# A change to a kernel

A Trainium2 kernel in raw Bass. Each change is traced through the code before it is run; then its result is given, and at the end why.

## The inputs

From the reference program:

~~~python
D_MODEL = 1024
BATCH = 1
SEQ = 512
DEPTH = 1
CHUNK = 64
Q_BLOCK = 128
N_MEM = 256
MIX_WIDTH = D_MODEL
FOX_WIDTH = MIX_WIDTH // 2
HGRN_WIDTH = MIX_WIDTH - FOX_WIDTH
FOX_HEAD_DIM = 64
FOX_HEADS = FOX_WIDTH // FOX_HEAD_DIM
HGRN_KEY_DIM = 128
HGRN_HEADS = HGRN_WIDTH // HGRN_KEY_DIM
HGRN_VAL_DIM = HGRN_WIDTH // HGRN_HEADS
X_HEADS = 4
X_HEAD_DIM = D_MODEL // X_HEADS
D_FF = 4 * D_MODEL
EPS = 1e-6
SPLITS = (FOX_WIDTH, FOX_WIDTH, FOX_WIDTH, FOX_HEADS, HGRN_WIDTH, HGRN_WIDTH, HGRN_WIDTH, HGRN_WIDTH)
IN_COLS = sum(SPLITS)
CONV_CH = D_MODEL
CONV_K = 31
D_INNER = 2 * D_MODEL
HEAD_DIM = 64
N_HEADS = D_INNER // HEAD_DIM
N_GROUPS = 8
HEADS_PER_GROUP = N_HEADS // N_GROUPS
D_STATE = 128
SSM_CONV_K = 4
XBC_CH = D_INNER + 2 * N_GROUPS * D_STATE
FFN_HIDDEN = ((8 * D_MODEL // 3 + 255) // 256) * 256
RMS_EPS = 1e-6
LN_EPS = 1e-5
OFF_Z = 2 * CONV_CH
OFF_XBC = OFF_Z + D_INNER
OFF_DT = OFF_XBC + XBC_CH
OFF_GATE = OFF_DT + N_HEADS
def setup_inputs(seed=0):
    out = dict(first_inputs(seed))
    for name, value in second_inputs(seed + 1).items():
        if name != "x":
            out[name + "_2"] = value
    return out
def setup_inputs(seed=0):
    import zlib
    import numpy as np
    out = dict(_drawn_inputs(seed))
    spreads = {}
    factors = {'hgrn_lb_logits': 7.492,
     'hgrn_norm_g': 4.696,
     'norm_x_g': 8.0,
     'norm_mem_g': 8.0,
     'gate_b_2': 8.0,
     'glu_b_2': 5.726,
     'conv_dw_b_2': 3.191,
     'conv_ln_b_2': 6.3,
     'conv_pw_b_2': 3.911,
     'ssm_conv_b_2': 2.914,
     'norm_ff_g': 8.0}
    for name, (base, spread) in spreads.items():
        noise = np.random.default_rng([zlib.crc32(name.encode()), seed]).standard_normal(out[name].shape)
        drawn = base * np.exp(spread * noise) if base else spread * noise
        out[name] = jnp.asarray(drawn.astype(out[name].dtype))
    for name, factor in factors.items():
        out[name] = (out[name] * factor).astype(out[name].dtype)
    return out
~~~

## The kernel

This version passes the check below. Parts that the changes do not touch are left out, as marked.

~~~python
from contextlib import ExitStack
import concourse.bass as bass
from concourse import mybir
import numpy as np
P = 128
S = 512
D = 1024
KT = D // P
TT = S // P
NMEM = 256
MT = NMEM // P
EPS = 1e-6
# ... lines 13 to 15 left out
HG = 4
# ... lines 17 to 26 left out
NSH = GROUPS * HPG
FF2 = 2816
F2T = FF2 // P
CHUNK2 = [8, 8, 6]
STRIP = KT * P
# ... lines 32 to 39 left out
def stream():
    at, out = {}, []
    def add(name, items):
        at[name] = len(out)
# ... lines 44 to 73 left out
AT, STREAM = stream()
NS = len(STREAM)
# ... lines 76 to 91 left out
def constants():
# ... lines 93 to 106 left out
    c[:, COFF["eps"]:COFF["eps"] + 3] = [[EPS, LN_EPS, EPS * EPS]]
# ... lines 108 to 118 left out
def strips_done(fills, lead=0):
    done, k = {-1: list(range(lead // KT))}, lead
    for s, n in enumerate(fills):
        done[s] = list(range(k // KT, (k + n) // KT))
        k += n
    return done
FOX_DONE = strips_done([n for f in FILLS for n in f])
MEM_DONE = strips_done(MEM_FILLS, sum(MEM_LEAD.values()))
DIRECT = list(range(4)) + [AT["mem"] + m for m in range(0, 2 * KT, 2)]
# ... lines 128 to 133 stand in the diff
def lows(j):
    return sum(n % 4 == j % 4 for n in range(j + 1) if n not in SUBBED)
def direct_turn(j):
    return sum(d % 4 == j % 4 for d in DIRECT if d <= j)
def block_kernel(nc, xT, memT, weights, weights6, vectors, consts, scratch, spill, outT):
    with ExitStack() as ctx:
        def sb(name, shape, dt=F32):
            return ctx.enter_context(nc.sbuf_tensor(name, shape, dt))
        sems = {}
        def sem(name):
            if name not in sems:
                sems[name] = ctx.enter_context(nc.semaphore(name))
            return sems[name]
# ... lines 147 to 149 left out
        NRAW = 2
        raw = [sb(f"raw{s}", [P, STRIP]) for s in range(NRAW)]
        wh = [sb(f"wh{s}", [P, STRIP], F32R) for s in range(4)]
        with ExitStack() as low_views:
            wl = [low_views.enter_context(nc.sbuf_tensor(f"wl{s}", [P, STRIP], F32R)) for s in range(4)]
# ... lines 155 to 161 left out
        ssum = sb("ssum", [P, S])
        std = sb("std", [P, S])
        sq = sb("sq", [P, 2, S])
        xt = sb("xt", [P, 2, S])
        small = sb("small", [P, 256])
        with nc.sbuf_tensor("arena_r", [P, ARENA], F32R) as arena_r:
            pass
        arena = sb("arena", [P, ARENA])
        with nc.sbuf_tensor("XBh", [P, KT * S], F32R) as xbh, nc.sbuf_tensor("XBl", [P, KT * S], F32R) as xbl:
            XB = (xbh, xbl)
        early = sb("early", [P, 2 * KT * S])
# ... lines 173 to 182 left out
        bank = [ctx.enter_context(nc.psum_tensor(f"bank{s}", [P, S], F32)) for s in range(4)]
        work = [ctx.enter_context(nc.psum_tensor(f"work{s}", [P, S], F32)) for s in range(4)]
        def V(name, t=0, n=1):
            return vec[:, VOFF[name] + t:VOFF[name] + t + n]
        def C(name, t=0):
            return cst[:, COFF[name] + t * P:COFF[name] + (t + 1) * P]
        ones, ident, tri = C("ones"), C("ident"), C("tri")
        reset = cst[:, COFF["reset"]:COFF["reset"] + S]
        def tile(a, n, w=S):
            if isinstance(n, int):
                return a[:, n * S:n * S + w]
            return a[:, bass.ds(n * S, w)]
        def blocks(a):
            return a.rearrange("p (a b) -> p a b", b=P)
        at = [0]
# ... lines 198 to 203 left out
        at = [0]
# ... lines 205 to 211 left out
        at = [r1]
        memk = carve(arena, at, KT * NMEM)
        at = [r1 + 2 * HG * S]
        memv = carve(arena, at, MT, D)
        at = [0]
        xqf, xP = carve(arena, at, KT * S), carve(arena, at, 4, NMEM)
        at = [r1 + HG * S]
# ... lines 219 to 221 left out
        at = [0]
# ... lines 223 to 234 left out
        gates = [lev[:, 0:S], lev[:, S:2 * S], acs, rstd[:, :], zs2[:, 0, 0, :], zs2[:, 0, 1, :],
                 xt[:, 0, :], xt[:, 1, :]]
        fsq, fsum = Mm, cbm
        dts, cols = carve(arena, at, TT, NSH), carve(arena, at, TT, NSH)
        at = [r5]
        acc = carve(arena, at, KT * S)
        mu, rs2 = carve(arena, at, S), carve(arena, at, S)
# ... lines 242 to 248 left out
        s_gq, s_gg, s_nr = small[:, 228:236], small[:, 236:244], small[:, 244:248]
        dl = small[:, 68 + 3 * NSH:68 + 5 * NSH].rearrange("p (c h) -> p c h", c=2)
        raw_ready = [sem(f"raw_ready{s}") for s in range(NRAW)]
        raw_free, strip_done = [sem(f"raw_free{s}") for s in range(NRAW)], sem("strip_done")
        w_lo = [sem(f"w_lo{s}") for s in range(4)]
        w_in, w_rounded, w_sub = {s: sem(f"w_in{s}") for s in range(4)}, sem("w_rounded"), sem("w_sub")
        bank_free = [sem(f"bank_free{s}") for s in range(4)]
        wk_done = [sem(f"wk_done{s}") for s in range(4)]
        wk_free = [sem(f"wk_free{s}") for s in range(4)]
        x_ready, h_upd, sq_done, ssum_rdy = sem("x_ready"), sem("h_upd"), sem("sq_done"), sem("ssum_rdy")
        loaded, const_rdy, hi_done = sem("loaded"), sem("const_rdy"), sem("hi_done")
        HI = {n: KT * k for k, n in enumerate(["in", "mem", "w_out", "xo", "pre", "conv", "mix", "ffn"])}
        XN, SQN, NORM = {}, {}, {}
        nx = nsq = nn = 0
        for name, tiles, sqs, norms in [
            ("in", KT, KT, 1), ("mem", KT, 0, 1), ("rec", 4, 0, 0), ("fox", 4, 0, 0), ("w_out", KT, KT, 1),
# ... lines 265 to 271 stand in the diff
        uses, used = {}, [0] * 4
        def wait_full(eng, key):
            b, n = uses[key]
            eng.wait_ge(wk_done[b], n + 1)
            return work[b]
        def free(ins, key):
            ins.then_inc(wk_free[uses[key][0]], 1)
        def wait_read(eng, key):
            b, n = uses[key]
            eng.wait_ge(wk_free[b], n + 1)
        block = ctx.enter_context(nc.Block())
        @block.tensor
        def _(pe):
            mm, turn = nc.tensor.matmul, nc.tensor.transpose
            def low_ready(j, i=None, per=4):
                if j in SUBBED:
                    pe.wait_ge(w_sub, SUBBED.index(j) + 1)
                else:
                    pe.wait_ge(w_lo[j % 4], val(16 * lows(j), i, 4 * per))
            def strip(j, X, kts=range(KT), xn=None, i=None, per=4, w=S):
                s = j % 4
                low_ready(j, i, per)
                if j >= 4 or i is not None:
                    pe.wait_ge(bank_free[s], val(j // 4, i, per // 4))
                for n, k in enumerate(kts):
                    if xn is not None:
                        pe.wait_ge(x_ready, val(xn[n] + 1, i, KT))
                    hi, lo = wh[s][:, k * P:(k + 1) * P], wl[s][:, k * P:(k + 1) * P]
                    mm(bank[s][:, 0:w], hi, tile(X[0], k, w), start=(n == 0), stop=False)
                    mm(bank[s][:, 0:w], hi, tile(X[1], k, w), start=False, stop=False)
                    last = mm(bank[s][:, 0:w], lo, tile(X[0], k, w), start=False, stop=(n == len(kts) - 1))
                last.then_inc(strip_done, 1)
            def strip_part(j, X, kts, first=False, last=False, xn=None):
                b = j % 4
                if first:
                    low_ready(j)
                    pe.wait_ge(bank_free[b], j // 4)
                for n, k in enumerate(kts):
                    if xn is not None:
                        pe.wait_ge(x_ready, xn[k] + 1)
                    hi, lo = wh[b][:, k * P:(k + 1) * P], wl[b][:, k * P:(k + 1) * P]
                    mm(bank[b][:, :], hi, tile(X[0], k), start=(first and n == 0), stop=False)
                    mm(bank[b][:, :], hi, tile(X[1], k), start=False, stop=False)
                    ins = mm(bank[b][:, :], lo, tile(X[0], k), start=False, stop=(last and n == len(kts) - 1))
                if last:
                    ins.then_inc(strip_done, 1)
            def strips_abreast(j, count, X, xn):
                for n in range(j, j + count):
                    low_ready(n)
                    pe.wait_ge(bank_free[n % 4], n // 4)
                for k in range(KT):
                    pe.wait_ge(x_ready, xn[k] + 1)
                    for s in [n % 4 for n in range(j, j + count)]:
                        hi, lo = wh[s][:, k * P:(k + 1) * P], wl[s][:, k * P:(k + 1) * P]
# ... lines 326 to 328 left out
                        if k == KT - 1:
                            last.then_inc(strip_done, 1)
            def tiles_from(name, n=KT):
                return [XN[name] + k for k in range(n)]
            def work_bank(key, b):
                uses[key] = (b, used[b])
                if used[b]:
                    pe.wait_ge(wk_free[b], used[b])
                used[b] += 1
                return work[b]
            def norm(k, b=3):
                w = work_bank(("norm", k), b)
                pe.wait_ge(ssum_rdy, k + 1)
                mm(w[:, :], ones, ssum[:, :], start=True, stop=True).then_inc(wk_done[b], 1)
            def norm_cols(k, done=None, total=None, between=None):
                w = work_bank(("norm", k), 3)
                pe.wait_ge(ssum_rdy, k + 1)
                parts = [(total or ssum)] + ([] if done is None else [sq[:, 1, :]])
                for n, part in enumerate(parts):
                    if n:
                        if between:
                            between()
                        pe.wait_ge(sq_done, done)
                    for c in range(TT):
                        last = mm(w[:, c:c + 1], part[:, c * P:(c + 1) * P], ones[:, 0:1], start=(n + c == 0),
                                  stop=(n == len(parts) - 1 and c == TT - 1))
                last.then_inc(wk_done[3], 1)
            def norm_spread(k, n, b=2):
                w = work_bank(("spread", k), b)
                pe.wait_ge(sem("n_rr"), n)
                for c in range(TT):
                    last = mm(w[:, c * P:(c + 1) * P], s_nr[:, c:c + 1].broadcast_to([P, P]), ident, start=True, stop=True)
                last.then_inc(wk_done[b], 1)
            def turn_tile(key, b, src, n=TT):
# ... lines 363 to 365 left out
                last.then_inc(wk_done[b], 1)
# ... lines 367 to 369 left out
            def thin_strip(j):
                s = j % 4
                pe.wait_ge(sem("thin"), 1)
                pe.wait_ge(bank_free[s], j // 4)
# ... lines 374 to 389 left out
            def fill(name, n, xn=None, w=S):
                for _ in range(n):
# ... lines 392 to 400 left out
                    hi, lo = wh[b][:, k * P:(k + 1) * P], wl[b][:, k * P:(k + 1) * P]
# ... lines 402 to 548 left out
            def x_out(k):
# ... lines 550 to 555 left out
                for c in range(MT):
                    hi, lo = [v[:, c, k * P:(k + 1) * P] for v in (memvh, memvl)]
# ... lines 558 to 574 left out
                    turn_tile(("xt", u - 1), 2, xP[:, (u - 1) % 4, :], MT)
# ... lines 576 to 611 left out
            def last_rows():
                w = work_bank("aend", 3)
                wait_read(pe, "dacs")
                mm(w[:, 0:3 * NSH], ident[:, P - 1:P].broadcast_to([P, P]), cols[:, 0:3, :].rearrange("p c h -> p (c h)"),
                   start=True, stop=True).then_inc(wk_done[3], 1)
            def group_turns(g):
# ... lines 618 to 626 left out
                last.then_inc(wk_done[3], 1)
                turn_tile(("x", g, 1), 1, x[1])
            def group_states(g):
                wait_read(pe, ("b", g))
                pe.wait_ge(sem("g_xde"), g + 1)
                for q in range(2):
# ... lines 633 to 636 left out
                    last.then_inc(wk_done[q], 1)
            def pair_out(g, q):
# ... lines 639 to 652 left out
                last.then_inc(wk_done[q], 1)
            def group_sums(g):
# ... lines 655 to 658 left out
                last.then_inc(wk_done[3], 1)
            def group_spread(g):
# ... lines 661 to 665 left out
                last.then_inc(wk_done[3], 1)
# ... lines 667 to 694 left out
            for n in range(KT):
                strip(AT["ssmout1"] + n, XB, xn=tiles_from("y1") if n == 0 else None)
                if n == 2:
                    norm(NORM["conv"])
                if n == 6:
                    norm(NORM["conv"] + 1)
            for n in range(KT):
                strip(AT["gconv"] + n, XA)
            for n in range(KT):
                strip(AT["pw"] + n, XB, xn=tiles_from("conv") if n == 0 else None)
            for n in range(KT):
                strip(AT["w_out2"] + n, XA, xn=tiles_from("mix") if n == 0 else None)
                if n == 0:
                    norm_spread(NORM["pre"], 2, 1)
            norm_cols(NORM["post"], SQN["post"] + KT)
            norm_spread(NORM["post"], 3)
            for c, nt in enumerate(CHUNK2):
                if c == 0:
                    strips_abreast(AT["gu0"], 3, XA, tiles_from("ffn"))
                    strip_part(AT["gu0"] + 3, XA, range(2), first=True)
                    norm_cols(NORM["ffn"])
                    strip_part(AT["gu0"] + 3, XA, range(2, 5))
                    norm_spread(NORM["ffn"], 4)
                    strip_part(AT["gu0"] + 3, XA, range(5, KT), last=True)
                    for n in range(4, 2 * nt):
                        strip(AT["gu0"] + n, XA)
                else:
# ... lines 722 to 744 stand in the diff
                sp.dma_start(wraw[j][:, :], weights[j]).then_inc(w_in[j], 16)
            def load_input(q):
                sp.dma_start(h[:, q * 2 * S:(q + 1) * 2 * S], xT[:, q * 2 * S:(q + 1) * 2 * S])\
                    .then_inc(sem(f"h_in{q}"), 16)
            sp.dma_start(vec[:, :], vectors).then_inc(sem("vec_loaded"), 16)
            load_first(0)
            load_input(0)
            load_input(1)
            load_first(1)
# ... lines 754 to 756 left out
            sp.dma_start(cst[:, :], consts).then_inc(loaded, 16)
            load_first(3)
            def load(j):
                a = staged_before(j)
                if a > 1:
                    sp.wait_ge(raw_free[a % 2], a // 2)
                w = weights[j] if j < NS_FULL else weights6[j - NS_FULL]
                sp.dma_start(raw[a % 2][:, 0:w.shape[1]], w).then_inc(raw_ready[a % 2], 16)
            def load_direct(j):
                sp.wait_ge(strip_done, j - 3)
                sp.dma_start(wraw[j % 4][:, :], weights[j]).then_inc(w_in[j % 4], 16)
# ... lines 768 to 774 left out
                load_direct(d)
            for j in range(n, first):
                load(j)
            a = staged_before(first)
            with sp.Fori(0, (NS_FULL - first) // 2) as i:
                for u in range(2):
                    sp.wait_ge(raw_free[u], i + a // 2)
                    sp.dma_start(raw[u][:, :], weights[bass.ds(i * 2 + (first + u), 1), :, :].rearrange("a p n -> (a p) n"))\
                        .then_inc(raw_ready[u], 16)
# ... lines 784 to 790 stand in the diff
                else:
# ... lines 792 to 797 stand in the diff
                w = weights[j] if j < NS_FULL else weights6[j - NS_FULL]
                a = staged_before(j)
                pool.wait_ge(raw_free[a % 2], a // 2 + 1)
                pool.dma_start(wl[j % 4][:, 0:w.shape[1]], w, accum_op=ALU.add).then_inc(w_lo[j % 4], 16)
# ... lines 802 to 807 stand in the diff
            ROUND_AT = {(AT["mem"] - 1 if d == AT["mem"] + 2 else d - 2): d for d in DIRECT[4:]}
            def high(j, i=None, per=4):
                a = staged_before(j)
                act.wait_ge(raw_ready[a % 2], val(16 * (a // 2 + 1), i, 8 * per))
                if j in LOCAL:
                    act_(wh[j % 4][:, :], raw[a % 2][:, :], ACT.Copy).then_inc(w_rounded, 1)
                    return
                act_(wh[j % 4][:, :], raw[a % 2][:, :], ACT.Copy)
                act_(wl[j % 4][:, :], raw[a % 2][:, :], ACT.Copy, scale=-1.0).then_inc(raw_free[a % 2], 1)
            def round_direct(j):
                act.wait_ge(w_in[j % 4], 16 * direct_turn(j))
                act_(wh[j % 4][:, :], wraw[j % 4][:, :], ACT.Copy).then_inc(w_rounded, 1)
            def step(j, i=None, per=4, last=False):
                if j + 4 < NS and not last and j + 4 not in DIRECT:
                    act.wait_ge(strip_done, val(j + 1, i, per))
# ... lines 823 to 825 left out
            def square(src, t, k, w=S):
                act.wait_ge(h_upd, k + 1)
                act_(sq[:, t % 2, 0:w], src, ACT.Square).then_inc(sq_done, 1)
            def high_tile(src, g, t, k, w=S):
                act.wait_ge(h_upd, k + 1)
                act_(tile(XA[0], t, w), src, ACT.Identity, scale=g).then_inc(hi_done, 1)
                act_(sq[:, t % 2, 0:w], src, ACT.Square).then_inc(sq_done, 1)
            def root(k, b=3, scale=1.0 / D, eps=EPS, dst=std, w=S):
                ps = wait_full(act, ("norm", k))
                free(act_(dst[:, 0:w], ps[:, 0:w], ACT.Sqrt, bias=eps_ap(eps), scale=scale), ("norm", k))
            def root_cols(k, eps=EPS):
                ps = wait_full(act, ("norm", k))
                free(act_(s_nr, ps[:, 0:TT], ACT.Sqrt, bias=eps_ap(eps), scale=1.0 / D), ("norm", k))
            def root_table():
                act_(s_tmp[:, 24:25], s_tmp[:, 24:25], ACT.Sqrt)
            def eps_ap(e):
                return cst[:, COFF["eps"] + EPS_AT[e]:COFF["eps"] + EPS_AT[e] + 1]
            def in_high(t):
                if t % 2 == 0:
                    act.wait_ge(sem(f"h_in{t // 2}"), 16)
                act_(tile(XA[0], t), tile(h, t), ACT.Identity, scale=V("mix_g", t)).then_inc(hi_done, 1)
# ... lines 847 to 855 left out
            for half in range(2):
                for t in range(4 * half, 4 * half + 4):
                    act_(in_sq[t], tile(h, t), ACT.Square).then_inc(sq_done, 1)
# ... lines 859 to 861 left out
            act_(neg_bf[:, :], C("neg"), ACT.Copy).then_inc(const_rdy, 1)
# ... lines 863 to 874 left out
            for n in range(3 * HG + 1):
                step(AT["hgrn"] + n)
                t = n % 4
                if n < 4:
                    act.wait_ge(sem("hg_raw"), n + 1)
                    act_(tile(hb, t), tile(hkk, t), ACT.Sigmoid)
                    act_(tile(hkk, t), tile(hkk, t), ACT.Sigmoid, scale=-1.0).then_inc(sem("hg_sig"), 1)
# ... lines 882 to 884 left out
                elif n == 8:
                    act.wait_ge(sem("f_abs"), 1)
                    act_(fa[0:FH, :], fa[0:FH, :], ACT.Exp, scale=-1.0).then_inc(sem("f_exp"), 1)
# ... lines 888 to 1068 left out
            act.wait_ge(sem("n_rr"), 1)
# ... lines 1070 to 1092 left out
            def spread(n):
# ... lines 1094 to 1096 left out
                    .then_inc(sem("spread"), 16)
            def leave(ins, j):
                ins.then_inc(bank_free[j % 4], 1)
            def group_in(g, k):
                j = AT["ssd", g, k]
                late = (g, k) in SPREAD_FIRST
# ... lines 1103 to 1134 left out
            def exps(g, q):
                n, hd = 2 * g + q, 4 * g + 2 * q
                act.wait_ge(sem("spread"), 16 * (n + 1))
                for hh in range(2):
                    for c in range(TT):
                        act_(Mm[:, hh, c * P:(c + 1) * P], Ab[:, hh, c * P:(c + 1) * P], ACT.Relu, scale=-1.0,
                             bias=cols[:, c, hd + hh:hd + hh + 1])
# ... lines 1142 to 1149 left out
            def y_square(g, q):
                act.wait_ge(sem("g_y"), 2 * g + q + 1)
                ins = act_(sq[:, q, :], zs2[:, g % 2, q, :], ACT.Square)
# ... lines 1153 to 1167 left out
            for g in range(-1, GROUPS):
                for k in range(6):
# ... lines 1170 to 1176 left out
                    if g + 1 < GROUPS:
                        group_in(g + 1, k)
                        for t in OUT0_AT.get((g + 1, k), []):
                            j = AT["out0", t]
                            step(j)
                            act.wait_ge(strip_done, j + 1)
# ... lines 1183 to 1207 left out
            act.dma_start(acc.rearrange("p (a b) -> p a b", a=KT), spill).then_inc(sem("acc_in"), 16)
# ... lines 1209 to 1212 left out
            for n in range(KT):
                step(AT["ssmout1"] + n)
                if n == 2:
                    ps = wait_full(act, ("norm", NORM["conv"]))
# ... lines 1217 to 1225 left out
            for t in range(KT):
                if t % 4 == 0:
                    step(AT["gconv"] + t // 4)
                act.wait_ge(strip_done, AT["ssmout1"] + KT)
# ... lines 1230 to 1234 left out
            for t in range(KT):
                step(AT["pw"] + t)
                act.wait_ge(sem("mixed"), t + 1)
                act_(tile(XA[0], t), tile(acc, t), ACT.Copy).then_inc(hi_done, 1)
            for n in range(KT):
# ... lines 1240 to 1244 left out
                act.wait_ge(strip_done, j + 1)
                if n == 0:
                    act.wait_ge(x_ready, XN["mix"] + KT)
                act.wait_ge(h_upd, SQN["post"] + n + 1)
                act_(sq[:, n % 2, :], bank[j % 4][:, :], ACT.Square).then_inc(sq_done, 1)
                leave(act_(cv(n), bank[j % 4][:, :], ACT.Copy), j)
            act.drain().then_inc(sem("post_in"), 1)
            root_cols(NORM["post"])
            step(AT["w_out2"] + KT - 1)
            for n in range(KT):
                act.wait_ge(h_upd, SQN["ffn"] + n + 1)
                act_(tile(XA[0], n), tile(h, n), ACT.Identity, scale=V("ffn_g", n)).then_inc(hi_done, 1)
                act_(tile(acc, n), tile(h, n), ACT.Square).then_inc(sq_done, 1)
            for n in range(2):
                step(AT["gu0"] + n)
            root_cols(NORM["ffn"])
            def act_gate(c, k, u, i=None):
                if i is not None or c or u > 1:
                    step(AT[f"gu{c}"] + u, i)
                if u % 2 == 0:
                    n = (0 if i is None else i * 2) + (k + u // 2 + 1)
                    act.wait_ge(sem("ff_g"), n)
                    act_(sq[:, u // 2 % 2, :], xt[:, u // 2 % 2, :], ACT.Sigmoid).then_inc(sem("ff_s"), 1)
            k = 0
            for c, nt in enumerate(CHUNK2):
                turns = nt // 2
                if c == 0:
                    for u in range(2 * nt):
                        act_gate(0, 0, u)
                else:
                    with act.Fori(0, turns) as i:
                        for u in range(4):
# ... lines 1277 to 1292 stand in the diff
            TTop, STT, TS = nc.vector.tensor_tensor, nc.vector.scalar_tensor_tensor, nc.vector.tensor_scalar
            copy = nc.vector.tensor_copy
            def taken(j, i=None, per=4):
                dve.wait_ge(strip_done, val(j + 1, i, per))
                return bank[j % 4]
            def leave(ins, j):
                ins.then_inc(bank_free[j % 4], 1)
            def sub_direct(j):
                if j in DIRECT:
                    dve.wait_ge(w_rounded, SUBBED.index(j) + 1)
                    TTop(wl[j % 4][:, :], wraw[j % 4][:, :], wh[j % 4][:, :].bitcast(F32), ALU.subtract).then_inc(w_sub, 1)
            def sub_local(j):
                if j in LOCAL:
                    a = staged_before(j)
                    dve.wait_ge(w_rounded, SUBBED.index(j) + 1)
                    TTop(wl[j % 4][:, :], raw[a % 2][:, :], wh[j % 4][:, :].bitcast(F32), ALU.subtract).then_inc(w_sub, 1)
# ... lines 1309 to 1313 left out
            def sum_square(t, k, w=S):
                dve.wait_ge(sq_done, k + 1)
                if t == 0:
                    copy(ssum[:, 0:w], sq[:, 0, 0:w])
                else:
                    TTop(ssum[:, 0:w], ssum[:, 0:w], sq[:, t % 2, 0:w], ALU.add)
                dve.drain()
# ... lines 1321 to 1325 left out
            def invert(k, dst, w=S):
                dve.drain().then_inc(ssum_rdy, 1)
                wait_read(dve, ("norm", k))
                nc.vector.reciprocal(dst[:, 0:w], std[:, 0:w])
                dve.drain()
            def cols_recip(k):
                wait_read(dve, ("norm", k))
                nc.vector.reciprocal(s_nr, s_nr)
                dve.drain().then_inc(sem("n_rr"), 1)
            def residual(n, name, j, g=None, sums=True):
                ps = taken(j)
                leave(TTop(tile(h, n), tile(h, n), ps[:, :], ALU.add), j)
                dve.drain().then_inc(h_upd, 1)
# ... lines 1339 to 1348 left out
            def in_sum(t):
                dve.wait_ge(sq_done, SQN["in"] + t + 1)
# ... lines 1351 to 1368 left out
            dve.drain().then_inc(h_upd, KT)
            dve.drain().then_inc(ssum_rdy, 1)
# ... lines 1371 to 1377 left out
            wait_read(dve, ("norm", NORM["in"]))
            nc.vector.reciprocal(rstd[:, :], std[:, :])
            dve.drain()
            def fox_in(n):
# ... lines 1382 to 1384 left out
                if name == "fv":
                    dve.wait_ge(wk_done[2] if t >= 2 else wk_done[t % 2], uses[("fv", t - 2) if t >= 2 else ("gi", t + 2)][1] + 1)
# ... lines 1387 to 1460 left out
            def nearest(t, l):
                half = 1 << (l - 1)
                def halves(a, k):
                    return a.rearrange("p (n c) -> p n c", c=2 * half)[:, :, k * half:(k + 1) * half]
# ... lines 1465 to 1506 left out
            for n in range(3 * HG + 1):
# ... lines 1508 to 1543 left out
                elif n == 6:
                    thin = AT["hgrn"] + n + 2
                    dve.wait_ge(w_lo[thin % 4], 16 * lows(thin))
                    hi, lo = [a[thin % 4].rearrange("p (k n) -> p k n", k=KT) for a in (wh, wl)]
# ... lines 1548 to 1761 left out
            for t in range(KT):
                ins = STT(xt[:, t % 2, :], tile(h, t), s_gg[:, t:t + 1], r[:, :], ALU.mult, ALU.mult)
# ... lines 1764 to 1855 left out
            def states(g, q):
                ps = wait_full(dve, ("st", g, q))
                copy(Ss[:, 0, :], ps[:, 0:P])
                for c in (1, 2):
                    dve.drain()
                    for hh in range(2):
                        hd = 4 * g + 2 * q + hh
                        ins = STT(Ss[:, c, hh * 64:(hh + 1) * 64], Ss[:, c - 1, hh * 64:(hh + 1) * 64],
# ... lines 1864 to 1883 left out
            def group_out(g):
                ps = wait_full(dve, ("gr", g))
                for q in range(2):
                    z = zs2[:, g % 2, q, :]
                    ins = STT(z, z, V("ssm_g", 2 * g + q), ps[:, :], ALU.mult, ALU.mult)
# ... lines 1889 to 1955 left out
            wait_read(dve, ("norm", NORM["conv"]))
            for n in range(KT):
                TTop(cv(n), cv(n), mu, ALU.subtract)
                dve.drain().then_inc(h_upd, 1)
# ... lines 1960 to 1964 left out
            dve.drain().then_inc(ssum_rdy, 1)
            out1(6)
            wait_read(dve, ("norm", NORM["conv"] + 1))
# ... lines 1968 to 1973 left out
            for n in range(KT):
                dve.wait_ge(hi_done, HI["conv"] + n + 1)
                TTop(tile(XB[1], n), cv(n), tile(XB[0], n).bitcast(F32), ALU.subtract).then_inc(x_ready, 1)
            dve.wait_ge(sem("gates_s"), 2)
            def mix_low(n):
                dve.wait_ge(hi_done, HI["mix"] + n + 1)
                TTop(tile(XA[1], n), tile(acc, n), tile(XA[0], n).bitcast(F32), ALU.subtract).then_inc(x_ready, 1)
# ... lines 1981 to 1990 left out
            def scale_residual(n):
                r = wait_full(dve, ("spread", NORM["pre"]))
                ins = STT(tile(h, n), tile(h, n), V("final_g", n), r[:, :], ALU.mult, ALU.mult)
                if n == KT - 1:
                    free(ins, ("spread", NORM["pre"]))
            for n in range(KT):
                dve.drain().then_inc(h_upd, 1)
# ... lines 1998 to 2000 left out
            dve.drain().then_inc(ssum_rdy, 1)
# ... lines 2002 to 2008 left out
            r = wait_full(dve, ("spread", NORM["post"]))
            for n in range(KT + 1):
                if n < KT:
                    ins = STT(xt[:, n % 2, :], cv(n), V("post_g", n), r[:, :], ALU.mult, ALU.mult)
                    if n == KT - 1:
                        free(ins, ("spread", NORM["post"]))
                if n:
                    TTop(tile(h, n - 1), tile(h, n - 1), xt[:, (n - 1) % 2, :], ALU.add)
                    dve.drain().then_inc(h_upd, 1)
# ... lines 2018 to 2022 left out
            dve.wait_ge(sq_done, SQN["ffn"] + KT)
# ... lines 2024 to 2027 left out
            dve.drain().then_inc(ssum_rdy, 1)
            sub_local(AT["gu0"] + 4)
            cols_recip(NORM["ffn"])
            sub_local(AT["gu0"] + 5)
            r = wait_full(dve, ("spread", NORM["ffn"]))
            free(copy(rstd[:, :], r[:, :]), ("spread", NORM["ffn"]))
            dve.drain()
            k = 0
            for c, nt in enumerate(CHUNK2):
                def gated(u, i):
                    j, x = AT[f"gu{c}"] + u, xt[:, u // 2, :]
                    ps = taken(j, i)
                    leave(TTop(x, ps[:, :], rstd[:, :], ALU.mult), j)
                    dve.drain().then_inc(sem("ff_g"), 1)
                    dve.wait_ge(sem("ff_s"), i * 2 + (k + u // 2 + 1))
                    TTop(x, x, sq[:, u // 2, :], ALU.mult)
# ... lines 2044 to 2046 left out
                    ps = taken(j + 1, i)
                    leave(TTop(x, x, ps[:, :], ALU.mult), j + 1)
                    dve.drain()
                    split(x, XB, i * 2 + u // 2)
                    dve.drain()
                if c == 0:
                    for i in range(nt // 2):
                        for u in (0, 2):
                            gated(u, i)
                            if (i, u) == (0, 0):
                                sub_local(AT["gu0"] + 6)
                else:
                    with dve.Fori(0, nt // 2) as i:
# ... lines 2060 to 2066 stand in the diff
                        leave(copy(tile(acc, n), ps[:, :]), j)
                        continue
# ... lines 2069 to 2089 stand in the diff
def by_features(a):
    t, f = a.shape
    return np.ascontiguousarray(a.T.reshape(f // P, P, t).transpose(1, 0, 2).reshape(P, -1))
def strip_of(w, n, k0=0, kn=KT):
    part = w[k0 * P:(k0 + kn) * P, n * P:(n + 1) * P]
    if part.shape[1] < P:
        part = np.pad(part, ((0, 0), (0, P - part.shape[1])))
    return part.reshape(kn, P, P).transpose(1, 0, 2).reshape(P, kn * P)
def columns(v):
# ... lines 2099 to 2101 left out
def lay_out(x):
# ... lines 2103 to 2106 left out
    part = {n: w_in[:, o[i]:o[i + 1]] for i, n in enumerate(["fq", "fk", "fv", "ff", "gq", "gf", "gi", "gg"])}
    o = np.cumsum([0, D, D, 2 * D, 2 * D, D, D, NSH, D, D])
    part |= {n: w_in2[:, o[i]:o[i + 1]] for i, n in
             enumerate(["val", "glu", "z", "xs", "bm", "cm", "dt", "gconv", "gssm"])}
    part |= {"memk": wkv[:, :D], "memv": wkv[:, D:], "w_out": g["w_out"][0], "xq": g["w_xq"][0], "xo": g["w_xo"][0],
             "w1": g["w1"][0], "w2": g["w2"][0], "ssmout": g["ssm_out_w_2"][0], "pw": g["conv_pw_w_2"][0],
             "w_out2": g["w_out_2"][0], "gate": gu[:, :FF2], "up": gu[:, FF2:], "down": g["w_down_2"][0]}
    full = np.stack([strip_of(part[s[0]], s[1], KT * (s[2] if len(s) > 2 else 0)) for s in STREAM[:NS_FULL]])
    six = np.stack([strip_of(part[s[0]], s[1], KT * s[2], CHUNK2[2]) for s in STREAM[NS_FULL:]])
    lb = g["hgrn_lb_logits"]
    taps = lambda w: w.reshape(w.shape[0], -1, P).transpose(2, 1, 0).reshape(P, -1)
    cols = {"mix_g": g["norm_mix_g"], "mem_g": g["norm_mem_g"], "x_g": g["norm_x_g"], "ff_g": g["norm_ff_g"],
# ... lines 2119 to 2124 left out
    cols = {k: columns(v) for k, v in cols.items()}
# ... lines 2126 to 2143 left out
~~~

## The check

Each version is built for the chip and then run in the instruction-level simulator with its race detector on. The run must end, and the outputs must be finite and agree with the reference within bounds. A version can fail by a data race, a semaphore race, a deadlock, NaN or inf, wrong values, a read of memory that it has not written, or a refusal by the build. The simulator fills memory that was never written with NaN and refuses most reads of bytes that still belong to an earlier tile.

## Change 1, to the kernel above

~~~diff
--- before.py
+++ after.py
@@ -128,6 +128,7 @@
 SPREAD_FIRST = [(g, k) for g in range(1, GROUPS) for k in (2, 5) if (g, k) not in ((5, 5), (6, 2))]
 LOCAL = [AT["xo"] + n for n in range(4, 8)] + [AT["gu0"] + n for n in range(4, 7)]
 BY_PE = 5
+HALVED, HALF = 3, S // 2
 SUBBED = sorted(DIRECT + LOCAL)
 def staged_before(j):
     return j - sum(d < j for d in DIRECT)
@@ -265,7 +266,7 @@
             ("xattn", KT, 0, 0), ("xo", KT, KT, 1), ("hid", 4 * KT, 0, 0), ("final", 0, KT, 1),
             ("pre", KT, 0, 1), ("y0", KT, 0, 0), ("y1", KT, 0, 0), ("conv", KT, KT, 2),
             ("mix", KT, 0, 0), ("post", 0, KT, 1), ("ffn", KT, KT, 1),
-            ("g0", KT, 0, 0), ("g1", KT, 0, 0), ("g2", CHUNK2[2], 0, 0), ("ffpost", 0, KT, 1),
+            ("g0", KT, 0, 0), ("g1", KT, 0, 0), ("g2", CHUNK2[2], 0, 0), ("ffpost", 0, KT + HALVED, 2),
         ]:
             XN[name], SQN[name], NORM[name] = nx, nsq, nn
             nx, nsq, nn = nx + tiles, nsq + sqs, nn + norms
@@ -722,23 +723,61 @@
                     with pe.Fori(0, nt // 2) as i:
                         for u in range(4):
                             strip(AT[f"gu{c}"] + u, XA, i=i)
-                for n in range(KT):
+                for n in range(KT - (HALVED if c == 2 else 0)):
                     strip(AT[f"down{c}"] + n, XB, kts=range(nt), xn=tiles_from(f"g{c}", nt) if n == 0 else None)
+            def half_strip(j, part, amid=None):
+                b, t0 = j % 4, part * HALF
+                if part == 0:
+                    low_ready(j)
+                pe.wait_ge(bank_free[b], j // 4 + part)
+                out = bank[b][:, t0:t0 + HALF]
+                for k in range(CHUNK2[2]):
+                    hi, lo = wh[b][:, k * P:(k + 1) * P], wl[b][:, k * P:(k + 1) * P]
+                    mm(out, hi, tile(XB[0], k)[:, t0:t0 + HALF], start=(k == 0), stop=False)
+                    mm(out, hi, tile(XB[1], k)[:, t0:t0 + HALF], start=False, stop=False)
+                    last = mm(out, lo, tile(XB[0], k)[:, t0:t0 + HALF], start=False, stop=(k == CHUNK2[2] - 1))
+                    if k == 3 and amid:
+                        amid()
+                last.then_inc(strip_done if part else sem("half_done"), 1)
+            def half_norm(part, between=None):
+                w, t0 = work_bank(("norm", NORM["ffpost"] + part), 3), part * HALF
+                done = SQN["ffpost"] + KT + part * HALVED
+                pe.wait_ge(ssum_rdy, NORM["ffpost"] + part + 1)
+                for n, summed in enumerate((ssum, sq[:, 1, :])):
+                    if n:
+                        if between:
+                            between()
+                        pe.wait_ge(sq_done, done)
+                    for c in range(TT // 2):
+                        last = mm(w[:, c:c + 1], summed[:, t0 + c * P:t0 + (c + 1) * P], ones[:, 0:1],
+                                  start=(n + c == 0), stop=(n == 1 and c == TT // 2 - 1))
+                last.then_inc(wk_done[3], 1)
+            def half_spread(part):
+                w = work_bank(("spread", NORM["ffpost"] + part), 2)
+                pe.wait_ge(sem("n_rr"), 5 + part)
+                for c in range(TT // 2):
+                    at = part * TT // 2 + c
+                    last = mm(w[:, c * P:(c + 1) * P], s_nr[:, at:at + 1].broadcast_to([P, P]), ident, start=True, stop=True)
+                last.then_inc(wk_done[2], 1)
+            for part in range(2):
+                for n in range(KT - HALVED, KT):
+                    amid = {(1, KT - 3): lambda: half_norm(0), (1, KT - 2): lambda: half_spread(0)}.get((part, n))
+                    half_strip(AT["down2"] + n, part, amid)
             sums = [work[0], work[1], bank[0], bank[1], bank[2]]
             def old_residual(n):
                 if n > 1:
-                    pe.wait_ge(bank_free[n - 2], sum(j % 4 == n - 2 for j in range(NS)))
+                    pe.wait_ge(bank_free[n - 2], sum(j % 4 == n - 2 for j in [*range(NS), *range(NS - HALVED, NS)]))
                 elif used[n]:
                     pe.wait_ge(wk_free[n], used[n])
-                mm(sums[n][:, :], ident, tile(h, n), start=True, stop=False)
-            norm_cols(NORM["ffpost"], SQN["ffpost"] + KT, between=lambda: old_residual(0))
+                mm(sums[n][:, 0:HALF], ident, tile(h, n)[:, HALF:], start=True, stop=False)
+            half_norm(1, between=lambda: old_residual(0))
             old_residual(1)
-            norm_spread(NORM["ffpost"], 5)
+            half_spread(1)
             for n in range(BY_PE):
                 if n > 1:
                     old_residual(n)
                 pe.wait_ge(sem("out_x"), n + 1)
-                mm(sums[n][:, :], ident, tile(acc, n), start=False, stop=True).then_inc(sem("out_sum"), 1)
+                mm(sums[n][:, 0:HALF], ident, tile(acc, n)[:, HALF:], start=False, stop=True).then_inc(sem("out_sum"), 1)
         @block.sync
         def _(sp):
             def load_first(j):
@@ -784,7 +823,7 @@
             for j in range(NS_FULL, NS):
                 load(j)
             def store(n):
-                sp.dma_start(outT[:, n * S:(n + 1) * S], tile(h, n)).then_inc(sem("stored"), 16)
+                sp.dma_start(outT[:, n * S + HALF:(n + 1) * S], tile(h, n)[:, HALF:]).then_inc(sem("stored"), 16)
             for n in (0, 1, 2, 5, 3, 6, 4, 7):
                 if n < BY_PE:
                     sp.wait_ge(sem("result_pe"), n + 1)
@@ -792,6 +831,7 @@
                     sp.wait_ge(sem("result"), n - BY_PE + 1)
                 store(n)
             sp.wait_ge(sem("stored"), 16 * KT)
+            sp.wait_ge(sem("half_stored"), 32)
         @block.gpsimd
         def _(pool):
             def low(j):
@@ -802,6 +842,14 @@
             for j in range(NS):
                 if j not in SUBBED:
                     low(j)
+            def halves(a, q):
+                return a[:, :].rearrange("p (n s) -> p n s", s=S)[:, 4 * q:4 * q + 4, 0:HALF]
+            for q in range(2):
+                pool.wait_ge(sem("half_x"), 4 * q + 4)
+                pool.dma_start(halves(h, q), halves(acc, q), accum_op=ALU.add).then_inc(sem("half_sum"), 16)
+            for q in range(2):
+                pool.wait_ge(sem("half_sum"), 32)
+                pool.dma_start(halves(outT, q), halves(h, q)).then_inc(sem("half_stored"), 16)
         @block.scalar
         def _(act):
             act_ = nc.scalar.activation
@@ -1277,16 +1325,29 @@
                             act_gate(c, k, u, i)
                 k += nt
                 for n in range(KT):
-                    if c == 2 and n == KT - 1:
-                        root_table()
                     step(AT[f"down{c}"] + n)
-                    if c == 2:
+                    if c == 2 and n < KT - HALVED:
                         square(tile(acc, n), n, SQN["ffpost"] + n)
-            root_cols(NORM["ffpost"])
+            def half_square(n, part):
+                cols = slice(part * HALF, (part + 1) * HALF)
+                act.wait_ge(h_upd, SQN["ffpost"] + n + part * HALVED + 1)
+                act_(sq[:, n % 2, cols], tile(acc, n)[:, cols], ACT.Square).then_inc(sq_done, 1)
+            def half_root(part):
+                ps = wait_full(act, ("norm", NORM["ffpost"] + part))
+                free(act_(s_nr[:, 2 * part:2 * part + 2], ps[:, 0:TT // 2], ACT.Sqrt, bias=eps_ap(EPS), scale=1.0 / D),
+                     ("norm", NORM["ffpost"] + part))
+            for n in range(KT - HALVED, KT):
+                half_square(n, 0)
+                if n == KT - 2:
+                    root_table()
+            half_root(0)
+            for n in range(KT - HALVED, KT):
+                half_square(n, 1)
+            half_root(1)
             sums = [work[0], work[1], bank[0], bank[1], bank[2]]
             for n in range(BY_PE):
                 act.wait_ge(sem("out_sum"), n + 1)
-                act_(tile(h, n), sums[n][:, :], ACT.Copy)
+                act_(tile(h, n)[:, HALF:], sums[n][:, 0:HALF], ACT.Copy)
                 act.drain().then_inc(sem("result_pe"), 1)
         @block.vector
         def _(dve):
@@ -2060,7 +2121,7 @@
                         for u in (0, 2):
                             gated(u, i)
                 k += nt
-                for n in range(KT):
+                for n in range(KT - (HALVED if c == 2 else 0)):
                     j = AT[f"down{c}"] + n
                     ps = taken(j)
                     if c == 0:
@@ -2069,21 +2130,64 @@
                     leave(TTop(tile(acc, n), tile(acc, n), ps[:, :], ALU.add), j)
                     if c == 2:
                         dve.drain().then_inc(h_upd, 1)
-                        if n < KT - 1:
-                            sum_square(n, SQN["ffpost"] + n)
-                            if n == KT - 2:
-                                dve.drain().then_inc(ssum_rdy, 1)
-                dve.drain()
-            cols_recip(NORM["ffpost"])
-            r = wait_full(dve, ("spread", NORM["ffpost"]))
+                        sum_square(n, SQN["ffpost"] + n)
+                dve.drain()
+            def early(n):
+                return tile(acc, n)[:, 0:HALF]
+            def late(n):
+                return tile(acc, n)[:, HALF:]
+            def half_taken(n, part):
+                j = AT["down2"] + n
+                if part:
+                    leave(TTop(late(n), late(n), taken(j)[:, HALF:], ALU.add), j)
+                else:
+                    dve.wait_ge(sem("half_done"), n - (KT - HALVED) + 1)
+                    leave(TTop(early(n), early(n), bank[j % 4][:, 0:HALF], ALU.add), j)
+                dve.drain().then_inc(h_upd, 1)
+            def half_sum(n, part):
+                cols = slice(part * HALF, (part + 1) * HALF)
+                dve.wait_ge(sq_done, SQN["ffpost"] + n + part * HALVED + 1)
+                TTop(ssum[:, cols], ssum[:, cols], sq[:, n % 2, cols], ALU.add)
+                dve.drain()
+            def half_recip(part):
+                wait_read(dve, ("norm", NORM["ffpost"] + part))
+                nc.vector.reciprocal(s_nr[:, 2 * part:2 * part + 2], s_nr[:, 2 * part:2 * part + 2])
+                dve.drain().then_inc(sem("n_rr"), 1)
+            def scale_early(tiles):
+                r = wait_full(dve, ("spread", NORM["ffpost"]))
+                for n in tiles:
+                    ins = STT(early(n), early(n), V("ffpost_g", n), r[:, 0:HALF], ALU.mult, ALU.mult)
+                    if n == KT - 1:
+                        free(ins, ("spread", NORM["ffpost"]))
+                    if n % 4 == 3:
+                        dve.drain().then_inc(sem("half_x"), 4)
+            a, b, c = range(KT - HALVED, KT)
+            half_taken(a, 0)
+            half_sum(a, 0)
+            half_taken(b, 0)
+            half_sum(b, 0)
+            dve.drain().then_inc(ssum_rdy, 1)
+            half_taken(c, 0)
+            half_recip(0)
+            half_taken(a, 1)
+            half_sum(a, 1)
+            half_taken(b, 1)
+            scale_early(range(2))
+            half_sum(b, 1)
+            dve.drain().then_inc(ssum_rdy, 1)
+            scale_early(range(2, 4))
+            half_taken(c, 1)
+            scale_early(range(4, KT))
+            half_recip(1)
+            r = wait_full(dve, ("spread", NORM["ffpost"] + 1))
             for n in range(BY_PE):
-                STT(tile(acc, n), tile(acc, n), V("ffpost_g", n), r[:, :], ALU.mult, ALU.mult)
+                STT(late(n), late(n), V("ffpost_g", n), r[:, 0:HALF], ALU.mult, ALU.mult)
                 dve.drain().then_inc(sem("out_x"), 1)
             for n in range(BY_PE, KT + 1):
                 if n < KT:
-                    STT(xt[:, n % 2, :], tile(acc, n), V("ffpost_g", n), r[:, :], ALU.mult, ALU.mult)
+                    STT(xt[:, n % 2, 0:HALF], late(n), V("ffpost_g", n), r[:, 0:HALF], ALU.mult, ALU.mult)
                 if n > BY_PE:
-                    TTop(tile(h, n - 1), tile(h, n - 1), xt[:, (n - 1) % 2, :], ALU.add)
+                    TTop(tile(h, n - 1)[:, HALF:], tile(h, n - 1)[:, HALF:], xt[:, (n - 1) % 2, 0:HALF], ALU.add)
                     dve.drain().then_inc(sem("result"), 1)
                 else:
                     dve.drain()
~~~

### Trace

1. Hunks in order.
 - Constants: HALVED=3, HALF=256.
 - Phase table: "ffpost" goes from (0, 8, 1) to (0, 11, 2).
 - PE: down2 keeps five whole strips. `half_strip`, `half_norm` and `half_spread` are new, touching bank[j%4], work[3], work[2] and `half_done`. The residual sums cover only the late 256 columns.
 - SP: stores only late halves and waits `half_stored` for 32.
 - Pool: accumulating DMAs h += acc on early halves (`half_x`, `half_sum`), then stores.
 - ACT: squares and roots by halves, plus late-half copies.
 - DVE: half takes, half sums, `half_recip`, `scale_early` and the late tail (`n_rr`, `h_upd`, `ssum_rdy`).

2. Table. "ffpost" is the last row, so the growth to 11 squares and 2 norms shifts no other base. The norm keys become NORM and NORM+1. The constant 5 in the old `norm_spread` equals the new `5 + part` for part 0, and part 1 takes 6. `half_recip` supplies exactly two more `n_rr` increments.

3. Bank hand-over. down2 tiles 5, 6, 7 are j = NS-3..NS-1, in three different banks. Part 0 waits `bank_free[b] >= j // 4`, the count left by earlier strips. DVE's `half_taken(n, 0)` waits `half_done` 1, 2, 3 and its add increments `bank_free`. Part 1 waits `j // 4 + 1`. Can PE write the late columns while DVE still reads the early ones of that bank? No: the increment rides on the reading instruction. Part 1's `start=(k == 0)` clears the bank's written bits, by the Trainium skill's PSUM page, but the early data has already been read and data is not cleared.

4. Final reuse. `old_residual(2..4)` uses bank[0..2], with a wait counting `[*range(NS), *range(NS - HALVED, NS)]`. A bank that held a half strip is therefore counted once more, matching its two `leave` calls, while a whole-strip bank keeps its count. Each late matmul into `sums[n][:, 0:HALF]` follows the last DVE read.

5. strip_done. Part 0 increments `half_done`, part 1 increments `strip_done`, in order 5, 6, 7. `taken(j)` waits j+1, so the counts agree. ACT's `step` waits only when `j + 4 < NS`, so j=NS-4 and beyond do not ask for late strips. Lines 823 to 825 are left out.

6. Square counts, relative to SQN. Whole tiles 0..4 give h_upd and sq_done 1..5; part 0 gives 6, 7, 8; part 1 gives 9, 10, 11. `half_square(5, 1)` waits 5+3+1=9, and `half_sum(6, 1)` waits 10. `half_norm` waits 8 and then 11. All match.

7. sq reuse. Slot n%2 is overwritten at tile n after h_upd for n. `half_square(7, 0)` writes slot 1 early once `half_taken(7, 0)` has incremented, which follows `half_sum(5, 0)` on DVE with a drain. `half_square(5, 1)` writes slot 1 late, and PE's `half_norm(0)` reads slot 1 early: disjoint columns. `half_square(7, 1)` follows `half_taken(7, 1)`, which comes after `half_sum(5, 1)`. No open overlap remains. ssum splits the same way: PE reads columns 0:256 while DVE updates 256:512.

8. Could the interleave deadlock? DVE: takes 5, 6, 7 early, with ssum_rdy before take 7, then `half_recip(0)`. That needs ACT's `half_root(0)`, which needs PE's `half_norm(0)` inside part 1 of tile 5, after k==3. PE gets there because `half_taken(5, 0)` freed the bank, and the square of tile 7 early depends only on part 0. PE then finishes tile 5, and within tile 6 `half_spread(0)` waits `n_rr` 5, which DVE gives before asking for tile 5 late. DVE `half_taken(6, 1)` comes after that. `half_spread(1)` reuses work[2] after `scale_early(range(4, KT))` frees it at n==7, which precedes `half_recip(1)`. `half_norm(1)` reuses work[3] after `half_root(0)`. No cycle.

9. Norm arithmetic. `half_norm` writes columns 0 and 1 of work[3]: start only at the first, the sq pass accumulates. ssum carries tiles 0..6 and sq slot 1 carries tile 7. `half_root(part)` fills s_nr columns 2*part..2*part+1, the same ones that `at = part * TT // 2 + c` spreads. r[:, 0:256] is fully written by two 128-column matmuls.

10. In-place scaling. `scale_early` overwrites acc early columns that ACT squared. Tiles 0..4 were observed through `sum_square`, 5 and 6 through `half_sum`, and 7 through the wait on `half_root(0)`, later in ACT's queue. Late scaling follows `half_recip(1)` likewise. PE's reads of late acc wait `out_x`.

11. Pool DMAs. `half_x` reaches 4 after drained tiles 0..3 and 8 after 4..7; the waits are 4 and 8. The DMA updates h early columns while PE, ACT and DVE touch h late columns: byte-disjoint. Earlier ACT reads of h precede DVE's wait `SQN["ffn"] + KT`. Both accumulate DMAs share `half_sum`, which the DMA page of the Trainium skill warns about for intermediate values. The only waits ask for 32, the full total, so both have landed before either store. The accumulate is issued by GpSimd, where that page requires it, and the q=0 and q=1 destinations are separate. outT gets early halves from Pool and late ones from SP, and SP waits 32 at the end.

12. Names. In the vector block `def early(n)` makes `early` local there, hiding the SBUF tensor `early`. A use of the tensor in that block before the definition would stop the build. None appears in the printed vector lines; the rest is left out. `a, b, c = range(...)` rebinds c only after the `gated` calls. `cols` and `at` are rebound inside helper functions only.

13. Tail. xt slots alternate with a drain each trip: n=5 writes slot 1, n=6 writes slot 0 and consumes slot 1, n=7 rewrites slot 1 after that drain. `result` and `result_pe` keep their counts.

14. Weighing. The riskiest new access is the Pool accumulate into h beside late-half traffic; `half_x` at 4 and 8 and the column split close it. The hidden name `early` remains a small build risk on unseen lines. The forecast is a pass.

Verdict before the run: it passes the check (chance of passing: 84 in 100).

### Result

The version passed the check. It also gave the right result on a Trainium2 chip.

## Why change 1 passed

A near version failed with a data race:

~~~text
PsumBankConflict: PSUM bank conflict (core 0): PE WRITE(bank3) and the earlier DVE READ(bank3) both use PSUM bank 3, partitions 0-31, and nothing orders them: the earlier instruction is DVE instruction #1679 and engine PE is only synchronized with DVE instructions through #1675.
Prior Instruction I-15872 : DVE TensorTensor wait:S[half_done]>=1 out=[dt.float32@arena_set+6896:[[15616, 128], [1, 256]]] in=[dt.float32@arena_set+6896:[[15616, 128], [1, 256]], dt.float32@bank3_set:[[512, 128], [1, 256]]] op=AluOpType.add 
[cut]
~~~

From that version to this one:

~~~diff
--- before.py
+++ after.py
@@ -730,5 +730,5 @@
                 if part == 0:
                     low_ready(j)
-                    pe.wait_ge(bank_free[b], j // 4)
+                pe.wait_ge(bank_free[b], j // 4 + part)
                 out = bank[b][:, t0:t0 + HALF]
                 for k in range(CHUNK2[2]):
@@ -767,5 +767,5 @@
             def old_residual(n):
                 if n > 1:
-                    pe.wait_ge(bank_free[n - 2], sum(j % 4 == n - 2 for j in range(NS)))
+                    pe.wait_ge(bank_free[n - 2], sum(j % 4 == n - 2 for j in [*range(NS), *range(NS - HALVED, NS)]))
                 elif used[n]:
                     pe.wait_ge(wk_free[n], used[n])
@@ -2143,5 +2143,5 @@
                 else:
                     dve.wait_ge(sem("half_done"), n - (KT - HALVED) + 1)
-                    TTop(early(n), early(n), bank[j % 4][:, 0:HALF], ALU.add)
+                    leave(TTop(early(n), early(n), bank[j % 4][:, 0:HALF], ALU.add), j)
                 dve.drain().then_inc(h_upd, 1)
             def half_sum(n, part):
~~~

The place most easily broken is the split of one PSUM bank in time: PE's second half of a down2 strip writes columns 256 to 511 of the bank whose columns 0 to 255 DVE is still adding into `acc`. The columns are disjoint, but the message counts the conflict by bank and partitions, and the Trainium skill's PSUM page says the same: any two engines on one bank and quadrant at once collide, disjoint columns included.

Two lines keep it apart: `leave(TTop(early(n), early(n), bank[j % 4][:, 0:HALF], ALU.add), j)` raises `bank_free` on the reading instruction, and PE waits `j // 4 + part` before each half. The extra increment is then counted in `old_residual` by `[*range(NS), *range(NS - HALVED, NS)]`.

The near version waited only under `part == 0` and its early add raised nothing. Its message names a PE write to bank3 against the DVE add that waits `half_done>=1`, the first half-strip's add (tile 5), with PE synchronized only through DVE #1675 while the add is #1679. The PE instruction itself is not shown, but by the printed lines it belongs to the second half of tile 5: tiles 6 and 7 use other banks, and `sums` uses only bank[0] to bank[2], so nothing else on PE writes bank3 after that add. The near version was not run on a chip as far as is shown; this version was, and gave the right result.

The trace in hindsight. The forecast was right. Step 3 decided it: the increment rides on the reading instruction and PE waits for it, and step 4 followed the extra count into the reuse. Step 3 asked about the bank and answered with that wait, but did not state the rule that disjoint columns of one bank collide; its remark on data already read concerns only the cleared bits. Step 9, "ssum carries tiles 0..6 and sq slot 1 carries tile 7", recounts correctly, as do the counts 9, 10, 11 in step 6. Steps 5 and 12 rested in part on left-out lines (`step`, and any earlier use of the tensor `early` in the vector block); the pass settles the hidden-name doubt, since the version built, and the deadlock question of step 8.

To carry over. When a PSUM bank is drained in column halves, check that the first half's reader releases the bank and that the next TensorE write to it waits for that release, since disjoint columns of one bank and quadrant still collide; then recount every later wait on that semaphore.
